# A change to a kernel

A Trainium2 kernel in raw Bass. Each change is traced through the code before it is run; then its result is given, and at the end why.

## The inputs

From the reference program:

~~~python
D_MODEL = 1024
BATCH = 1
SEQ = 512
DEPTH = 2
CHUNK = 64
EPS = 1e-6
ROPE_THETA = 10000.0
A_WIDTH = 512
A_GROUPS = 4
A_GROUP_DIM = A_WIDTH // A_GROUPS
A_BLOCK = 128
B_HEADS = 4
B_HEAD_DIM = 128
B_WIDTH = B_HEADS * B_HEAD_DIM
IDX_HEADS = 8
IDX_DIM = 64
TOPK_MAX = 256
Q_BLOCK = 128
SPLIT_SIZES = (A_WIDTH, A_WIDTH, A_WIDTH,
               B_WIDTH, B_WIDTH, B_WIDTH, B_WIDTH,
               IDX_HEADS * IDX_DIM, IDX_DIM, IDX_HEADS,
               D_MODEL, D_MODEL)
IN_WIDTH = sum(SPLIT_SIZES)
kernel_name = "hybrid_gmlp_dsa_gated_trunk"
_drawn_inputs = setup_inputs
def setup_inputs(seed: int = 0) -> dict:
    key = jax.random.key(seed)
    ks = jax.random.split(key, 16)
    f32 = jnp.float32
    nrm = lambda k, shape, scale: jax.random.normal(k, shape, f32) * scale
    return {
        "x": jax.random.normal(ks[0], (BATCH, SEQ, D_MODEL), f32),
        "norm_g": 1.0 + nrm(ks[1], (DEPTH, D_MODEL), 0.02),
        "w_in": nrm(ks[2], (DEPTH, D_MODEL, IN_WIDTH), D_MODEL ** -0.5),
        "gate_b": nrm(ks[3], (DEPTH, 2, D_MODEL), 0.02),
        "a_ln_g": 1.0 + nrm(ks[4], (DEPTH, A_WIDTH), 0.02),
        "a_ln_b": nrm(ks[5], (DEPTH, A_WIDTH), 0.02),
        "a_ws": nrm(ks[6], (DEPTH, A_GROUPS, A_BLOCK, A_BLOCK), A_BLOCK ** -0.5),
        "a_bs": 1.0 + nrm(ks[7], (DEPTH, A_GROUPS, A_BLOCK), 0.02),
        "q_norm_g": 1.0 + nrm(ks[8], (DEPTH, B_HEAD_DIM), 0.02),
        "k_norm_g": 1.0 + nrm(ks[9], (DEPTH, B_HEAD_DIM), 0.02),
        "w_oa": nrm(ks[10], (DEPTH, A_WIDTH, D_MODEL), A_WIDTH ** -0.5),
        "w_ob": nrm(ks[11], (DEPTH, B_WIDTH, D_MODEL), B_WIDTH ** -0.5),
        "w_out": nrm(ks[12], (DEPTH, D_MODEL, D_MODEL), D_MODEL ** -0.5),
    }
def setup_inputs(seed=0):
    import zlib
    import numpy as np
    out = dict(_drawn_inputs(seed))
    spreads = {}
    factors = {'norm_g': 3.473,
     'gate_b': 8.0,
     'a_ln_g': 8.0,
     'a_ln_b': 8.0,
     'a_bs': 8.0,
     'q_norm_g': 8.0,
     'k_norm_g': 8.0}
    for name, (base, spread) in spreads.items():
        noise = np.random.default_rng([zlib.crc32(name.encode()), seed]).standard_normal(out[name].shape)
        drawn = base * np.exp(spread * noise) if base else spread * noise
        out[name] = __import__('jax').numpy.asarray(drawn.astype(out[name].dtype))
    for name, factor in factors.items():
        out[name] = (out[name] * factor).astype(out[name].dtype)
    return out
~~~

## The kernel

This version passes the check below. Parts that the changes do not touch are left out, as marked.

~~~python
from contextlib import ExitStack
import concourse.bass as bass
import numpy as np
from concourse import mybir
from concourse.alu_op_type import AluOpType as ALU
F32 = mybir.dt.float32
F32R = mybir.dt.float32r
ACT = mybir.ActivationFunctionType
AX = mybir.AxisListType
P = 128
DEPTH, SEQ, D = 2, 512, 1024
CHUNK = 64
EPS = 1e-6
ROPE_THETA = 10000.0
A_WIDTH, A_GROUPS = 512, 4
HEADS, DH = 4, 128
IH, ID = 8, 64
TOPK = min(256, SEQ // 4)
SPLITS = dict(u=A_WIDTH, va=A_WIDTH, za=A_WIDTH, q=HEADS * DH, k=HEADS * DH, vb=HEADS * DH, zb=HEADS * DH,
              iq=IH * ID, ik=ID, iw=IH, ga=D, gb=D)
COL = dict(zip(SPLITS, np.cumsum([0] + list(SPLITS.values())[:-1]).tolist()))
IN_WIDTH = sum(SPLITS.values())
TILES = SEQ // P
ORDER = [1, 0, 3, 2]
assert TOPK >= P
KD = D // P
W512 = 512
SMALL = ID + IH
INDEX = IH * ID + SMALL
ROT_I = (IH + 1) * ID
ATT_SCALE = DH ** -0.5
IDX_SCALE = ID ** -0.5 * IH ** -0.5
FILL = -(2.0 ** 126)
TAKEN = -(2.0 ** 127)
SILU_HALF = 0.5
GROUPS = [
    ("iq", "w_in", COL["iq"], 4), ("k", "w_in", COL["k"], 4), ("q", "w_in", COL["q"], 4),
    ("vb", "w_in", COL["vb"], 4), ("va", "w_in", COL["va"], 4), ("u", "w_in", COL["u"], 4),
    ("zb", "w_in", COL["zb"], 4), ("za", "w_in", COL["za"], 4),
    ("ga", "w_in", COL["ga"], 4), ("ga", "w_in", COL["ga"] + W512, 4),
    ("oa", "w_oa", 0, 8),
    ("gb", "w_in", COL["gb"], 4), ("gb", "w_in", COL["gb"] + W512, 4),
    ("ob", "w_ob", 0, 8),
    ("out", "w_out", 0, 14),
]
N_PARAMS = 5
TOKEN_MAJOR = {"iq", "k", "q", "vb", "va", "out"}
FIRST_JOB = np.cumsum([0] + [g[3] for g in GROUPS]).tolist()
NJOBS = FIRST_JOB[-1]
NQ = 4
RAW = 4
WARM_UP = 20
GBANKS = 3
PRODUCTS = ["a11", "a12", "s5", "s6", "s3", "s4", "a22"]
W_BLOCK = {"a11": (0, 0), "a12": (1, 0), "s5": (0, 1), "s6": (1, 1), "s3": (1, 1), "s4": (0, 1), "a22": (1, 0)}
W_ADDS = {"s5", "s3", "s4", "a22"}
W_HOME = {"a11": (0, 0), "a12": (0, 1), "s5": (1, 0), "s6": (1, 1), "s3": (0, 0), "s4": (1, 0), "a22": (1, 1)}
SUM_BANK = {"a11": (2, 1), "a12": (7, 3), "s5": (5, 6), "s6": (5, 6), "s3": (2, 1), "s4": (2, 1), "a22": (2, 1)}
OPENS = {"a11", "a12", "s5"}
GOES_TO = {"a11": (0, 0, 1), "a12": (0, 0, 1), "s5": (1, 1, -1), "s6": (0, 1, -1), "s3": (0, 1, -1), "s4": (1, 1, -1),
           "a22": (1, 0, 1)}
HALF_K = KD // 2
OUT_G = len(GROUPS) - 1
OUT_U = OUT_G * NQ
UNITS = OUT_U + 2 * len(PRODUCTS)
LATE_UNITS = [0, 1, 3, 4, 5, 6, 7, 8, 9, 10]
S6_JOB, S3_JOB, S4_JOB, BOTTOM_JOB = 3, 5, 7, 8
def jobs_of(name):
    return [FIRST_JOB[g] + j for g in range(len(GROUPS)) if GROUPS[g][0] == name for j in range(GROUPS[g][3])]
JOB_IQ, JOB_K, JOB_Q, JOB_VB, JOB_VA, JOB_U, JOB_ZB, JOB_ZA, JOB_GA, JOB_OA, JOB_GB, JOB_OB, JOB_OUT = (
    jobs_of(n) for n in ("iq", "k", "q", "vb", "va", "u", "zb", "za", "ga", "oa", "gb", "ob", "out"))
PLAIN = JOB_OUT[0]
BANK_USES = [sum(n % GBANKS == b for n in range(PLAIN)) + (b > 0) for b in range(GBANKS)]
def job_of(name, pos):
    return PLAIN + 2 * PRODUCTS.index(name) + pos
def tiles_of_job(n):
    i, pos = divmod(n - PLAIN, 2)
    name = PRODUCTS[i]
    low, half, sign = GOES_TO[name]
    return name, pos, 2 * low + 1 - pos, half, sign
TILE_DONE = {t: max(n - PLAIN + 1 for n in JOB_OUT if tiles_of_job(n)[2] == t) for t in range(TILES)}
assert [TILE_DONE[t] for t in ORDER] == [9, 10, 13, 14]
AFTER_QI = {JOB_IQ[t] + 2: t for t in range(TILES)}
AFTER_K = {JOB_K[t] + 2: t for t in range(TILES)}
AFTER_Q = {JOB_Q[t] + 2: t for t in range(TILES)}
IDX_STEPS = [(b, h) for b in range(1, TILES) for h in range(IH)]
AFTER_IDX = {6 + n // 2: [n - n % 2, n - n % 2 + 1] for n in range(len(IDX_STEPS))}
AFTER_WS = JOB_VA[2]
LN_TILES = {JOB_ZB[0]: [0, 1], JOB_ZB[1]: [2, 3]}
AFTER_MIX = {JOB_ZB[3]: [0, 1], JOB_ZA[0]: [2, 3]}
ATT_STEPS = [(h, b) for b in range(TILES) for h in range(HEADS)]
_slots = list(range(JOB_ZA[2], JOB_GA[-1] + 1)) + JOB_OA[1::2] + JOB_GB
AFTER_ATT = {_slots[i]: i for i in range(len(ATT_STEPS) + 2)}
SPLIT_YB = {JOB_GB[4]: [0, 1], JOB_GB[5]: [2], JOB_GB[6]: [3]}
assert min(SPLIT_YB) > max(AFTER_ATT)
X_AFTER = {2: [1], 3: [2], 4: [3]}
ROUNDS = TOPK // 8
TOPK_SLOTS = {10: [(1, 1)], 11: [(1, 1)], 12: [(1, 2)], 13: [(1, 2)], 14: [(1, 2)], 15: [(1, 3)], 16: [(1, 3)],
              17: [(1, 2)], 18: [(2, 3)], 19: [(2, 3)], 20: [(2, 3)], 21: [(2, 3)], 22: [(2, 3)],
              23: [(2, 1), (3, 2)], 28: [(3, 2)], 29: [(3, 1)], **{s: [(3, 1)] for s in range(32, 43)}}
class Signal:
    def __init__(self, ctx, nc, name, per_layer, seeded=True):
        self.sem, self.per = ctx.enter_context(nc.semaphore(name)), per_layer
        self.seeded = seeded
    def at(self, layer, n):
        return layer * self.per + (self.per if self.seeded else 0) + n
class Steps:
    def __init__(self, ctx, nc, name):
        self.sem, self.n, self.waited = ctx.enter_context(nc.semaphore(name)), 0, 0
    def link(self, engine, instruction):
        self.mark(instruction)
        self.join(engine)
    def mark(self, instruction):
        self.n += 1
        instruction.then_inc(self.sem, 1)
    def join(self, engine):
        if self.n > self.waited:
            engine.wait_ge(self.sem, self.n)
            self.waited = self.n
    def end_layer(self, engine):
        self.join(engine)
        engine.sem_clear(self.sem)
        self.n = self.waited = 0
def trunk(nc, x, norm_g, w_in, gate_b, a_ln_g, a_ln_b, a_ws, a_bs, q_norm_g, k_norm_g, w_oa, w_ob, w_out,
          ident, rope_cs, out):
    ctx = ExitStack()
    with ctx:
        def sb(name, shape, dt=F32, keep=ctx):
            return keep.enter_context(nc.sbuf_tensor(name, shape, dt))
        w_hi1 = sb("w_hi1", [P, KD, W512], F32R)
        with ExitStack() as early:
            index_hi = sb("index_hi", [P, KD, INDEX], F32R, keep=early)
            s_raw = sb("s_raw", [P, KD, SMALL], keep=early)
        w_hi0 = sb("w_hi0", [P, KD, W512], F32R)
        with ExitStack() as early:
# ... lines 136 to 138 left out
            with ExitStack() as inner:
                s4_hl = sb("s4_hl", [P, 2, HALF_K, SEQ // 2], F32R, keep=inner)
            with ExitStack() as inner:
                qi_t = sb("qi_t", [P, 2, IH // 2, SEQ - P], F32R, keep=inner)
                ki_hi = sb("ki_hi", [P, SEQ], F32R, keep=inner)
                ki_lo = sb("ki_lo", [P, SEQ], F32R, keep=inner)
        g_a = sb("g_a", [P, KD, SEQ])
# ... lines 146 to 164 left out
        with ExitStack() as early:
            norm_bc = sb("norm_bc", [P, D], keep=early)
            lng_bc = sb("lng_bc", [P, A_WIDTH], keep=early)
            lnb_bc = sb("lnb_bc", [P, A_WIDTH], keep=early)
# ... lines 169 to 209 left out
        bank = [ctx.enter_context(nc.psum_tensor(f"bank{i}", [P, W512], F32)) for i in range(8)]
        def sig(name, per, seeded=True):
            return Signal(ctx, nc, name, per, seeded)
        s_x0 = [ctx.enter_context(nc.semaphore(f"x_in{t}")) for t in range(TILES)]
        s_small_in = sig("small_weights_in", 16, False)
        s_norm0 = ctx.enter_context(nc.semaphore("first_norm_in"))
        s_norm = ctx.enter_context(nc.semaphore("second_norm_in"))
# ... lines 217 to 219 left out
        s_wraw = [ctx.enter_context(nc.semaphore(f"weights_raw{i}")) for i in range(RAW)]
        s_wadd = [ctx.enter_context(nc.semaphore(f"weights_added{i}")) for i in range(RAW)]
        s_whi = sig("weights_hi", UNITS)
        s_wlo = sig("weights_lo", UNITS)
        s_shi = sig("small_weights_hi", 1)
        s_slo = sig("small_weights_lo", 1)
        s_init = ctx.enter_context(nc.semaphore("tiles_initialised"))
# ... lines 227 to 263 left out
        s_ma = sig("branch_a_gated", KD)
        s_sum = sig("branches_added", KD)
        s_mhi = sig("merged_pair_hi", KD // 2)
        s_mlo = sig("merged_pair_lo", KD // 2)
        s_bhi = sig("merged_bottom_hi", 1)
        s_blo = sig("merged_bottom_lo", 1)
        s_qk = sig("scores", len(ATT_STEPS))
        s_max = sig("score_max", len(ATT_STEPS))
# ... lines 272 to 280 left out
        s_res = sig("residual_added", len(JOB_OUT))
        s_s5 = sig("s5_pair_made", HALF_K // 2)
        s_s5hi = sig("s5_pair_hi_written", HALF_K // 2)
        s_s5lo = sig("s5_pair_lo_written", HALF_K // 2)
        s_s6 = sig("s6_s3_made", 1)
        s_s4 = sig("s4_made", 1)
        s_shi3 = sig("s6_s3_s4_hi_written", 3)
        s_slo3 = sig("s6_s3_s4_lo_written", 3)
        s_out = ctx.enter_context(nc.semaphore("out_stored"))
        s_stash = sig("x_stashed_tiles_01", 16, False)
        s_stash2 = sig("x_stashed_tiles_23", 16, False)
        s_eye = ctx.enter_context(nc.semaphore("identity_in"))
        vec = Steps(ctx, nc, "vector_steps")
        act_ = Steps(ctx, nc, "scalar_steps")
        poo = Steps(ctx, nc, "gpsimd_steps")
        def seed(engine, *signals):
            for s in signals:
                engine.sem_inc(s.sem, s.per)
        block = ctx.enter_context(nc.Block())
        def block_cols(b):
            at = sum(P * (c + 1) for c in range(1, b))
            return slice(at, at + P * (b + 1))
        def weights(g):
            if g == 0:
                return index_hi[:, :, 0:W512], index_lo[:, :, 0:W512]
            return (w_hi1[:], w_lo1[:]) if g % 2 else (w_hi0[:], w_lo0[:])
        def slot_free(layer, g):
            if g >= 2:
                return s_job.at(layer, FIRST_JOB[g - 1])
            return s_job.at(layer, (job_of("s3", 1) + 1 if g == 0 else NJOBS) - NJOBS)
        def raw_slot(layer, u):
            return (layer * UNITS + u) % RAW
        def landed(layer, u):
            slot = raw_slot(layer, u)
            before = [(k, v) for k in range(layer + 1) for v in range(UNITS if k < layer else u + 1)
                      if raw_slot(k, v) == slot and unit_adds(v) == unit_adds(u)]
            return (s_wadd if unit_adds(u) else s_wraw)[slot], 16 * len(before)
        def unit_adds(u):
            return u >= OUT_U and PRODUCTS[(u - OUT_U) // 2] in W_ADDS
        def out_weights(layer, u):
            name, part = PRODUCTS[(u - OUT_U) // 2], (u - OUT_U) % 2
            low, half = W_BLOCK[name]
            row = low * HALF_K * P + 2 * part * P
            return w_out[layer:layer + 1, row:row + 2 * P, half * W512:(half + 1) * W512] \
                .rearrange("a (k p) n -> p (a k) n", p=P)
        def out_home(name):
            region, upper = W_HOME[name]
            k = slice(HALF_K * upper, HALF_K * upper + HALF_K)
            return ((w_hi1, w_lo1) if region else (w_hi0, w_lo0)), k
        def home(layer, u):
            if u < OUT_U:
                g, qt = divmod(u, NQ)
                return [w[:, 2 * qt:2 * qt + 2] for w in weights(g)], slot_free(layer, g)
            i, part = divmod(u - OUT_U, 2)
            name = PRODUCTS[i]
            pair, k = out_home(name)
            used = dict(a11=FIRST_JOB[OUT_G - 1], a12=FIRST_JOB[OUT_G - 1], s5=PLAIN, s6=PLAIN, s3=job_of("a11", 1) + 1,
                        s4=job_of("s5", 1) + 1, a22=job_of("s6", 1) + 1)[name]
            return [w[:, k.start + 2 * part:k.start + 2 * part + 2] for w in pair], s_job.at(layer, used)
        def small_view(tile, s):
            return tile[:, 2 * s:2 * s + 2].rearrange("p a (b q) -> p (a b) q", b=2)
        def top(tile, k=slice(0, HALF_K)):
            return tile[:, k, 0:SEQ // 2]
        def bottom(tile, k=slice(0, HALF_K)):
            return tile[:, k, SEQ // 2:SEQ]
        def left_operand(name):
            upper = slice(HALF_K, KD)
            return {"a11": (top(h_hi), top(h_lo)), "a12": (top(h_hi, upper), top(h_lo, upper)),
                    "a22": (bottom(h_hi, upper), bottom(h_lo, upper)), "s5": (bottom(h_hi), bottom(h_lo)),
                    "s6": (small_view(yb_hi, 0), small_view(yb_lo, 0)),
                    "s3": (small_view(yb_hi, 1), small_view(yb_lo, 1)),
                    "s4": (s4_hl[:, 0], s4_hl[:, 1])}[name]
        s4_raw = t_half[:].rearrange("p a (b q) -> p (a b) q", b=2)
        SUMS = ["s6", "s3", "s4"]
        def raw_sum(name):
            return {"s6": top(g_b, slice(HALF_K, KD)), "s3": top(g_b), "s4": s4_raw}[name]
        def quarters_in(j, engine):
            g = next(i for i in range(len(GROUPS)) if FIRST_JOB[i] <= j < FIRST_JOB[i + 1])
            if g == OUT_G:
                return [OUT_U + 4 + i for i, job in enumerate(LATE_UNITS) if job == j - PLAIN]
            slots = [0, 1, 2, 2] if GROUPS[g][3] == NQ else dict(scalar=[0, 1, 2, 3], vector=[1, 2, 4, 5])[engine]
            return [NQ * (g + 1) + qt for qt in range(NQ) if slots[qt] == j - FIRST_JOB[g]]
        @block.sync
        def _(sp):
            def x_in(i):
                t = ORDER[i]
                sp.dma_start(x_sb[:, t, :], x[t * P:(t + 1) * P, :]).then_inc(s_x0[i], 16)
            x_in(0)
            for layer in range(DEPTH):
                for u in range(UNITS):
                    g, qt = divmod(u, NQ)
                    if layer == 0:
                        for i in X_AFTER.get(u, []):
                            x_in(i)
                    if unit_adds(u):
                        continue
                    if layer > 0 or u >= RAW:
                        sp.wait_ge(s_wlo.sem, s_wlo.at(layer, u - RAW + 1))
                    slot = raw_slot(layer, u)
                    if u >= OUT_U:
                        part = out_weights(layer, u)
                    else:
                        name, matrix, col, _ = GROUPS[g]
                        src = dict(w_in=w_in, w_oa=w_oa, w_ob=w_ob)[matrix][layer:layer + 1]
                        if matrix in ("w_oa", "w_ob"):
                            part = src[:, qt * P:(qt + 1) * P, :].rearrange("a p (c n) -> (a p) c n", c=2)
                        else:
                            part = src[:, 2 * qt * P:(2 * qt + 2) * P, col:col + W512] \
                                .rearrange("a (k p) n -> p (a k) n", p=P)
                    sp.dma_start(w_raw[:, slot], part).then_inc(s_wraw[slot], 16)
            for name in ("a12", "s3", "s4", "a22"):
                for pos in range(2):
                    n = job_of(name, pos)
                    _, _, t, half, _ = tiles_of_job(n)
                    cols = slice(half * W512, (half + 1) * W512)
                    sp.wait_ge(s_res.sem, s_res.at(DEPTH - 1, n - PLAIN + 1))
                    sp.dma_start(out[t * P:(t + 1) * P, cols], x_sb[:, t, cols]).then_inc(s_out, 16)
            sp.wait_ge(s_out, 16 * 2 * TILES)
        @block.gpsimd
        def _(pool):
            seed(pool, s_xg, s_cos)
            for layer in range(DEPTH):
                l = slice(layer, layer + 1)
                pool.wait_ge(s_mlo.sem, s_mlo.at(layer, 0))
                pool.wait_ge(s_blo.sem, s_blo.at(layer, 0))
                pool.wait_ge(s_s5lo.sem, s_s5lo.at(layer, 0))
                pool.wait_ge(s_slo3.sem, s_slo3.at(layer, 0))
                if layer:
                    pool.dma_start(norm_bc[:], norm_g[layer]).then_inc(s_norm, 16)
                pool.dma_start(s_raw[:], w_in[l, :, COL["ik"]:COL["ik"] + SMALL]
                               .rearrange("a (k p) n -> p (a k) n", p=P)).then_inc(s_small_in.sem, 16)
                pool.wait_ge(s_xn.sem, s_xn.at(layer, 1))
                pool.dma_start(rope[:], rope_cs).then_inc(s_rope.sem, 16)
                for dst, src in ((kg_bc, k_norm_g), (qg_bc, q_norm_g)):
                    pool.dma_start(dst[:], src[l].to_broadcast([P, dst.shape[1]])).then_inc(s_kq.sem, 16)
                parameters = [
                    (lng_bc, a_ln_g[l].to_broadcast([P, A_WIDTH])),
                    (lnb_bc, a_ln_b[l].to_broadcast([P, A_WIDTH])),
                    (bs_bc, a_bs[l].rearrange("a (g i) -> a g i", g=A_GROUPS).to_broadcast([P, A_GROUPS, P])),
                    (ws_raw, a_ws[l].rearrange("a g i j -> i (a g) j")),
                    (gate_raw, gate_b[l].rearrange("a p c -> (a p) c"))]
                pool.wait_ge(s_xn.sem, s_xn.at(layer, 2))
                pool.wait_ge(s_res.sem, s_res.at(layer, 0))
                for t in range(TILES):
                    pool.wait_ge(s_x0[t], 16)
                stash = out.rearrange("(t p) d -> p t d", p=P)
                pool.dma_start(stash[:, 0:2], x_sb[:, 0:2]).then_inc(s_stash.sem, 16)
                pool.wait_ge(s_kq.sem, s_kq.at(layer, 32))
                pool.wait_ge(s_rope.sem, s_rope.at(layer, 16))
                def times_cos(n, tile, heads, dim, cos):
                    pool.wait_ge(s_rot.sem, s_rot.at(layer, n))
                    nc.gpsimd.tensor_tensor(
                        rope_a[:, 0:heads * dim].rearrange("p (h d) -> p h d", h=2 * heads),
                        tile.rearrange("p (h d) -> p h d", h=2 * heads),
                        cos.unsqueeze(1).to_broadcast([P, 2 * heads, dim // 2]), ALU.mult).then_inc(s_cos.sem, 1)
                for n in range(TILES):
                    pool.wait_ge(s_stage.sem, s_stage.at(layer, n + 1))
                    b = ORDER[n]
                    first = 0 if b else IH
                    times_cos(n, stage[:, n % 2, first * ID:ROT_I], IH + 1 - first, ID, ci[:, b])
                for n in range(2 * TILES):
                    g_bc = kg_bc if n < TILES else qg_bc
                    tile = stage[:, (TILES + n) % 2, 0:HEADS * DH].rearrange("p (h d) -> p h d", h=HEADS)
                    pool.wait_ge(s_rinv.sem, s_rinv.at(layer, n + 1))
                    poo.link(pool, nc.gpsimd.tensor_tensor(
                        tile, tile, rstd[:, HEADS * n:HEADS * n + HEADS].unsqueeze(2).to_broadcast([P, HEADS, DH]),
                        ALU.mult))
                    nc.gpsimd.tensor_tensor(tile, tile, g_bc[:].unsqueeze(1).to_broadcast([P, HEADS, DH]),
                                            ALU.mult).then_inc(s_xg.sem, 1)
                    pool.wait_ge(s_xg.sem, s_xg.at(layer, n + 1))
                    times_cos(TILES + n, stage[:, (TILES + n) % 2, 0:HEADS * DH], HEADS, DH, cq[:, n % TILES])
                    if n == 0:
                        pool.dma_start(stash[:, 2:4], x_sb[:, 2:4]).then_inc(s_stash2.sem, 16)
                    if n < N_PARAMS:
                        dst, src = parameters[n]
                        pool.dma_start(dst[:], src).then_inc(s_par.sem, 16)
                pool.wait_ge(s_yblo.sem, s_yblo.at(layer, HEADS))
                pool.wait_ge(s_stash.sem, s_stash.at(layer, 16))
                pool.wait_ge(s_stash2.sem, s_stash2.at(layer, 16))
                pool.dma_start(x_sb[:], out.rearrange("(t p) d -> p t d", p=P)).then_inc(s_xback.sem, 16)
                for u in range(OUT_U, UNITS):
                    if unit_adds(u):
                        slot = raw_slot(layer, u)
                        pool.wait_ge(s_wlo.sem, s_wlo.at(layer, u - RAW + 1))
                        pool.dma_start(w_raw[:, slot], out_weights(layer, u), accum_op=ALU.add) \
                            .then_inc(s_wadd[slot], 16)
                poo.end_layer(pool)
        @block.tensor
        def _(pe):
            seed(pe, s_job, s_xt, s_rott, s_idxp, s_wst, s_mix, s_qk, s_pt, s_pv)
            pe.wait_ge(s_eye, 16)
            def transpose_x(layer, t):
                pe.wait_ge(s_xn.sem, s_xn.at(layer, t + 1))
                if t >= 2:
                    pe.wait_ge(s_hlo.sem, s_hlo.at(layer, 2 * (t - 1)))
                for half in range(2):
                    dst = bank[3 + 2 * (t % 2) + half]
                    for k in range(4):
                        kk = 4 * half + k
                        last = nc.tensor.transpose(dst[:, k * P:(k + 1) * P], xn[:, t % 2, kk * P:(kk + 1) * P], eye[:])
                    last.then_inc(s_xt.sem, 1)
            def transpose_rotated(layer, n):
                pe.wait_ge(s_rot.sem, s_rot.at(layer, n + 1))
                if n == 0:
                    pe.wait_ge(s_hlo.sem, s_hlo.at(layer, 2 * TILES))
                else:
                    pe.wait_ge(s_rotc.sem, s_rotc.at(layer, n))
                if 1 <= n <= TILES:
                    pe.wait_ge(s_ilo.sem, s_ilo.at(layer, n))
                index = n < TILES
                for c in range(0 if index and ORDER[n] == 0 else 4):
                    last = nc.tensor.transpose(bank[5][:, c * P:(c + 1) * P], rot[:, c * P:(c + 1) * P], eye[:])
                if index:
                    last = nc.tensor.transpose(bank[6][:, 0:P], rot[:, IH * ID:IH * ID + 2 * ID], eye[:])
                last.then_inc(s_rott.sem, 1)
            def index_logits(layer, n):
                b, h = IDX_STEPS[n]
                if n < 2:
                    pe.wait_ge(s_ilo.sem, s_ilo.at(layer, TILES))
                else:
                    pe.wait_ge(s_relu.sem, s_relu.at(layer, n - 1))
                dst, q = bank[3 + n % 2][:, 0:P * (b + 1)], qi_t[:, h % 2, h // 2, (b - 1) * P:b * P]
                nc.tensor.matmul(dst, q, ki_lo[:, 0:P * (b + 1)], start=True, stop=False)
                nc.tensor.matmul(dst, q, ki_hi[:, 0:P * (b + 1)], start=False, stop=True).then_inc(s_idxp.sem, 1)
            def transpose_ws(layer):
                pe.wait_ge(s_par.sem, s_par.at(layer, 16 * N_PARAMS))
                pe.wait_ge(s_rotc.sem, s_rotc.at(layer, 3 * TILES))
                for g in range(A_GROUPS):
                    last = nc.tensor.transpose(bank[5][:, g * P:(g + 1) * P], ws_raw[:, g], eye[:])
                last.then_inc(s_wst.sem, 1)
            def mix(layer, g):
                if g == 0:
                    pe.wait_ge(s_ln.sem, s_ln.at(layer, TILES))
                    pe.wait_ge(s_wsc.sem, s_wsc.at(layer, 1))
                    pe.wait_ge(s_wsz.sem, s_wsz.at(layer, 1))
                    pe.wait_ge(s_relu.sem, s_relu.at(layer, len(IDX_STEPS)))
                for n in range(TILES):
                    last = nc.tensor.matmul(bank[3 + g][:, n * P:(n + 1) * P], v_a[:, n, g * P:(g + 1) * P],
                                            ws_t[:, g], start=True, stop=True)
                last.then_inc(s_mix.sem, 1)
            def attend(layer, i):
                if i >= 2:
                    h, b = ATT_STEPS[i - 2]
                    pe.wait_ge(s_ptc.sem, s_ptc.at(layer, i - 1))
                    if h == 0 and b:
                        pe.wait_ge(s_yb.sem, s_yb.at(layer, b))
                    for c in range(b + 1):
                        last = nc.tensor.matmul(bank[7][:, h * P:(h + 1) * P], v_b[:, c, h * DH:(h + 1) * DH],
                                                probs_t[:, c * P:(c + 1) * P], start=(c == 0), stop=(c == b))
                    last.then_inc(s_pv.sem, 1)
                if 1 <= i <= len(ATT_STEPS):
                    h, b = ATT_STEPS[i - 1]
                    pe.wait_ge(s_prob.sem, s_prob.at(layer, i))
                    if i >= 2:
                        pe.wait_ge(s_ptc.sem, s_ptc.at(layer, i - 1))
                    for c in range(b + 1):
                        last = nc.tensor.transpose(bank[5][:, c * P:(c + 1) * P],
                                                   probs[:, (i - 1) % 2, c * P:(c + 1) * P], eye[:])
                    last.then_inc(s_pt.sem, 1)
                if i < len(ATT_STEPS):
                    h, b = ATT_STEPS[i]
                    if i == 0:
                        pe.wait_ge(s_um.sem, s_um.at(layer, A_GROUPS))
                    if i >= 2:
                        pe.wait_ge(s_max.sem, s_max.at(layer, i - 1))
                    nc.tensor.matmul(bank[3 + i % 2][:, 0:P * (b + 1)], q_t[:, h, b * P:(b + 1) * P],
                                     k_t[:, h, 0:P * (b + 1)], start=True, stop=True).then_inc(s_qk.sem, 1)
            def three_pass(dst, pairs, ready=None):
                for n, (s_h, s_l, m_h, m_l) in enumerate(pairs):
                    if ready:
                        ready(n)
                    nc.tensor.matmul(dst, s_h, m_l, start=(n == 0), stop=False)
                    nc.tensor.matmul(dst, s_l, m_h, start=False, stop=False)
                    last = nc.tensor.matmul(dst, s_h, m_h, start=False, stop=(n == len(pairs) - 1))
                return last
            def out_job(layer, n):
                name, pos, t, half, _ = tiles_of_job(n)
                dst = bank[SUM_BANK[name][pos]]
                tok = slice((1 - pos) * P, (2 - pos) * P)
                if name == "a11":
                    b = SUM_BANK[name][pos]
                    pe.wait_ge(s_free[b].sem, s_free[b].at(layer, BANK_USES[b] - 1))
                elif name == "a12":
                    pe.wait_ge(s_yb.sem, s_yb.at(layer, TILES))
                elif name != "s5":
                    before = dict(s6="s5", s3="a11", s4="s3", a22="s4")[name]
                    pe.wait_ge(s_res.sem, s_res.at(layer, job_of(before, pos) - PLAIN + 1))
                (w_hi, w_lo), w_k = out_home(name)
                a_hi, a_lo = left_operand(name)
                for k in range(HALF_K):
                    if pos == 0 and k % 2 == 0:
                        pe.wait_ge(s_wlo.sem, s_wlo.at(layer, OUT_U + 2 * PRODUCTS.index(name) + k // 2 + 1))
                    if name == "a11":
                        pe.wait_ge(s_mlo.sem, s_mlo.at(layer, k // 2 + 1))
                    elif name == "a12":
                        pe.wait_ge(s_mlo.sem, s_mlo.at(layer, (HALF_K + k) // 2 + 1))
                    elif name == "s5":
                        pe.wait_ge(s_s5lo.sem, s_s5lo.at(layer, k // 2 + 1))
                    elif name == "a22":
                        pe.wait_ge(s_blo.sem, s_blo.at(layer, 1))
                    elif name in SUMS and k == 0:
                        pe.wait_ge(s_slo3.sem, s_slo3.at(layer, SUMS.index(name) + 1))
                    wk, first = w_k.start + k, k == 0 and name in OPENS
                    nc.tensor.matmul(dst[:], a_hi[:, k, tok], w_lo[:, wk], start=first, stop=False, skip_group_check=True)
                    nc.tensor.matmul(dst[:], a_lo[:, k, tok], w_hi[:, wk], start=False, stop=False, skip_group_check=True)
                    last = nc.tensor.matmul(dst[:], a_hi[:, k, tok], w_hi[:, wk], start=False, stop=(k == HALF_K - 1),
                                            skip_group_check=True)
                last.then_inc(s_job.sem, 1)
            def job(layer, g, j):
# ... lines 590 to 602 left out
                    def ready(k):
                        if j == 0:
                            pe.wait_ge(s_wlo.sem, s_wlo.at(layer, NQ * g + k + 1))
                            pe.wait_ge(done.sem, done.at(layer, k + 1))
                else:
# ... lines 608 to 614 left out
                    def ready(k):
                        if j == 0 and k % 2 == 0:
                            pe.wait_ge(s_wlo.sem, s_wlo.at(layer, NQ * g + k // 2 + 1))
                last = three_pass(dst[:], pairs, ready)
                last.then_inc(s_job.sem, 1)
            def index_job(layer, t):
                tok, half = slice(ORDER[t] * P, (ORDER[t] + 1) * P), INDEX // 2
                pe.wait_ge(s_free[t % GBANKS].sem, s_free[t % GBANKS].at(layer, t // GBANKS))
                def products(dst, first, k, width=half):
                    for n, (h, w) in enumerate(((h_hi, index_lo), (h_lo, index_hi), (h_hi, index_hi))):
                        last = nc.tensor.matmul(dst[:, 0:width], h[:, k, tok], w[:, k, first:first + width],
                                                start=(k == 0 and n == 0), stop=(k == KD - 1 and n == 2))
                    return last
                if ORDER[t] == 0:
                    for k in range(KD):
                        if k % (KD // 2) == 0:
                            pe.wait_ge(s_hlo.sem, s_hlo.at(layer, 2 * t + k // (KD // 2) + 1))
                        if k == KD // 2 and t + 1 < TILES:
                            transpose_x(layer, t + 1)
                        last = products(bank[t % GBANKS], IH * ID, k, SMALL)
                    last.then_inc(s_job.sem, 1)
                    return
                for ks in ((range(KD // 2), range(KD // 2, KD)) if t == 0 else (range(KD),)):
                    for k in ks:
                        if k % (KD // 2) == 0:
                            pe.wait_ge(s_hlo.sem, s_hlo.at(layer, 2 * t + k // (KD // 2) + 1))
                        if k == KD // 2 and t + 1 < TILES and (t or not layer):
                            transpose_x(layer, t + 1)
                        if t == 0 and k % 2 == 0:
                            pe.wait_ge(s_wlo.sem, s_wlo.at(layer, k // 2 + 1))
                        products(bank[t % GBANKS], 0, k)
# ... lines 646 to 648 left out
                    for k in ks:
                        if t == 2 and k == KD // 2:
                            transpose_rotated(layer, 0)
                        last = products(bank[7], half, k)
# ... lines 653 to 655 left out
            transpose_x(0, 0)
            for layer in range(DEPTH):
                for g in range(len(GROUPS)):
                    for j in range(GROUPS[g][3]):
                        n = FIRST_JOB[g] + j
                        if n >= NJOBS - 2 and layer + 1 < DEPTH:
                            transpose_x(layer + 1, n - NJOBS + 2)
                        if g == 0:
# ... lines 664 to 683 left out
        def _(act):
            seed(act, s_whi, s_shi, s_xstd, s_hhi, s_small, s_stage, s_rotc, s_relu, s_va, s_u, s_wsc,
                 s_lnstd, s_tanh, s_yahi, s_ga, s_gb, s_mhi, s_exp, s_ptc, s_ybhi, s_bhi, s_s5hi, s_shi3, *s_free)
            act.dma_start(eye[:], ident).then_inc(s_eye, 16)
            act.dma_start(norm_bc[:], norm_g[0]).then_inc(s_norm0, 16)
            nc.scalar.preload_act_table(ACT.Sqrt)
            def rounded(layer, u):
                (hi, _), free = home(layer, u)
                sem, value = landed(layer, u)
                act.wait_ge(sem, value)
                act.wait_ge(s_job.sem, free)
                nc.scalar.activation(hi, w_raw[:, raw_slot(layer, u)], ACT.Copy).then_inc(s_whi.sem, 1)
            def merged_hi(layer, pair):
                act.wait_ge(s_sum.sem, s_sum.at(layer, 2 * pair + 2))
                k = slice(2 * pair, 2 * pair + 2)
                nc.scalar.activation(top(h_hi, k), top(g_b, k), ACT.Copy, scale=0.5).then_inc(s_mhi.sem, 1)
            def bottom_hi(layer):
                k = slice(HALF_K, KD)
                act.wait_ge(s_sum.sem, s_sum.at(layer, KD))
                nc.scalar.activation(bottom(h_hi, k), bottom(g_b, k), ACT.Copy, scale=0.5).then_inc(s_bhi.sem, 1)
            def s5_rounded(layer, pair):
                act.wait_ge(s_s5.sem, s_s5.at(layer, pair + 1))
                k = slice(2 * pair, 2 * pair + 2)
                nc.scalar.activation(bottom(h_hi, k), bottom(g_b, k), ACT.Copy, scale=0.5).then_inc(s_s5hi.sem, 1)
            def sum_rounded(layer, name):
                if name == "s6":
                    act.wait_ge(s_s6.sem, s_s6.at(layer, 1))
                    act.wait_ge(s_job.sem, s_job.at(layer, JOB_OB[-1] + 1))
                if name == "s4":
                    act.wait_ge(s_s4.sem, s_s4.at(layer, 1))
                nc.scalar.activation(left_operand(name)[0], raw_sum(name), ACT.Copy,
                                     scale=-0.5 if name == "s3" else 0.5).then_inc(s_shi3.sem, 1)
            def root(layer, dst, src, scale=1.0):
                return nc.scalar.activation(dst, src, ACT.Sqrt, bias=eps[:], scale=scale)
            def head_std(layer, n, src):
                c = HEADS * n
                for h in range(HEADS):
                    act_.mark(nc.scalar.activation(bank[7][:, h * DH:(h + 1) * DH], src[:, h * DH:(h + 1) * DH], ACT.Square,
                                                   scale=DH ** -0.5, accum_out=ms[:, c + h:c + h + 1]))
                act_.join(act)
                act_.mark(root(layer, std[:, c:c + HEADS], ms[:, c:c + HEADS]))
            def evacuate(layer, n):
# ... lines 726 to 729 left out
                if n in JOB_IQ:
# ... lines 731 to 734 left out
                    if ORDER[t] == 0:
                        act_.mark(nc.scalar.activation(stage[:, t % 2, IH * ID:INDEX], src[:, 0:SMALL], ACT.Copy))
                    else:
                        half = INDEX // 2
# ... lines 739 to 809 left out
            def beside(layer, n):
# ... lines 811 to 828 left out
                if n in AFTER_ATT:
                    i = AFTER_ATT[n]
                    if i >= 1 and i <= len(ATT_STEPS):
                        b = ATT_STEPS[i - 1][1]
                        w = P * (b + 1)
# ... lines 834 to 866 left out
            def x_std(layer, t):
                c = 2 * TILES * HEADS + t
                act.wait_ge(s_res.sem, s_res.at(layer, TILE_DONE[ORDER[t]] - len(JOB_OUT)))
                act.wait_ge(s_x0[t], 16)
                if t == 0:
                    act.wait_ge(s_max.sem, s_max.at(layer, 0))
                act_.link(act, nc.scalar.activation(score[:, 0:D], x_sb[:, ORDER[t]], ACT.Square, scale=D ** -0.5,
                                                    accum_out=ms[:, c:c + 1]))
                root(layer, std[:, c:c + 1], ms[:, c:c + 1]).then_inc(s_xstd.sem, 1)
            def h_rounded(layer, t):
                used = job_of("s3", 1) if ORDER[t] < TILES // 2 else JOB_OUT[-1]
                act.wait_ge(s_job.sem, s_job.at(layer, used + 1 - NJOBS))
                for half in range(2):
                    act.wait_ge(s_xt.sem, s_xt.at(layer, 2 * t + half + 1))
                    nc.scalar.activation(h_hi[:, 4 * half:4 * half + 4, ORDER[t] * P:(ORDER[t] + 1) * P],
                                         bank[3 + 2 * (t % 2) + half][:].rearrange("p (c q) -> p c q", c=4),
                                         ACT.Copy).then_inc(s_hhi.sem, 1)
            act.wait_ge(s_init, 1)
            x_std(0, 0)
            for layer in range(DEPTH):
                if layer == 0:
                    rounded(layer, 0)
                    h_rounded(layer, 0)
                    rounded(layer, 1)
                    x_std(layer, 1)
                act.wait_ge(s_small_in.sem, s_small_in.at(layer, 16))
                nc.scalar.activation(index_hi[:, :, W512:INDEX], s_raw[:], ACT.Copy).then_inc(s_shi.sem, 1)
                if layer == 0:
                    rounded(layer, 2)
# ... lines 896 to 899 left out
                for n in range(NJOBS):
                    if n + 1 < TILES and (n or not layer):
                        h_rounded(layer, n + 1)
                    for u in quarters_in(n, "scalar"):
# ... lines 904 to 909 left out
                    beside(layer, n)
                    if layer + 1 < DEPTH:
                        if n == JOB_OUT[9]:
                            nc.scalar.preload_act_table(ACT.Sqrt)
# ... lines 914 to 927 left out
        def _(dve):
            seed(dve, s_wlo, s_slo, s_ilo, s_ghalf, s_xn, s_hlo, s_rinv, s_rot, s_idx, s_wsz, s_lnv, s_ln, s_um, s_zused,
                 s_ya, s_yalo, s_ma, s_sum, s_mlo, s_max, s_prob, s_yb, s_yblo, s_res, s_blo, s_s5, s_s5lo, s_s6, s_s4, s_slo3)
            vec.mark(nc.vector.memset(diag[:], 0.0))
            vec.join(dve)
# ... lines 933 to 937 left out
            def remainder(layer, u):
                dve.wait_ge(s_whi.sem, s_whi.at(layer, u + 1))
                (hi, lo), _ = home(layer, u)
                nc.vector.tensor_tensor(lo, w_raw[:, raw_slot(layer, u)], hi.bitcast(F32), ALU.subtract) \
                    .then_inc(s_wlo.sem, 1)
            def rotate(layer, n, dst, tile, heads, dim, sin):
                w, half = heads * dim, dim // 2
                src = tile[:, 0:w].rearrange("p (h d) -> p h d", h=heads)
                b = rope_b[:, 0:w].rearrange("p (h d) -> p h d", h=heads)
                first, second, sine = slice(0, half), slice(half, dim), sin.unsqueeze(1).to_broadcast([P, heads, half])
                vec.mark(nc.vector.scalar_tensor_tensor(b[:, :, first], src[:, :, second], -1.0, sine, ALU.mult, ALU.mult))
                vec.mark(nc.vector.tensor_tensor(b[:, :, second], src[:, :, first], sine, ALU.mult))
                vec.join(dve)
                dve.wait_ge(s_cos.sem, s_cos.at(layer, n + 1))
                return nc.vector.tensor_tensor(dst, rope_a[:, 0:w], rope_b[:, 0:w], ALU.add)
# ... lines 953 to 970 left out
            def index_remainder(layer, t):
                dve.wait_ge(s_rotc.sem, s_rotc.at(layer, t + 1))
                b = ORDER[t]
                four, col = bank[5][:].rearrange("p (c q) -> p c q", c=4), slice((b - 1) * P, b * P)
                for odd in range(2 if b else 0):
                    part, other = (slice(ID * o, ID * o + ID) for o in (odd, 1 - odd))
                    vec.mark(nc.vector.tensor_tensor(qi_t[other, odd, :, col], four[part],
                                                     qi_t[part, odd, :, col].bitcast(F32), ALU.subtract))
                col = slice(b * P, (b + 1) * P)
                vec.link(dve, nc.vector.tensor_tensor(ki_lo[:, col], bank[6][:, 0:P], ki_hi[:, col].bitcast(F32),
                                                      ALU.subtract))
                dve.sem_inc(s_ilo.sem, 1)
# ... lines 983 to 997 left out
            def topk_round(b, r):
                s = score[:, block_cols(b)]
                vec.link(dve, nc.vector.max(top8[:], s))
                vec.link(dve, nc.vector.match_replace(s, top8[:], s, TAKEN))
                if r == ROUNDS - 1:
                    vec.link(dve, nc.vector.tensor_scalar(s, s, TAKEN, FILL, ALU.not_equal, ALU.mult))
            def attention_scale(layer, i):
                w = P * (ATT_STEPS[i][1] + 1)
                dve.wait_ge(s_exp.sem, s_exp.at(layer, i + 1))
                vec.link(dve, nc.vector.reciprocal(row_inv[:, i:i + 1], row_sum[:, i:i + 1]))
                nc.vector.tensor_scalar(probs[:, i % 2, 0:w], probs[:, i % 2, 0:w], row_inv[:, i:i + 1], None,
                                        ALU.mult).then_inc(s_prob.sem, 1)
            def attention_max(layer, i):
                b = ATT_STEPS[i][1]
                w = P * (b + 1)
                mask = score[:, block_cols(b)] if b else diag[:]
                dve.wait_ge(s_qk.sem, s_qk.at(layer, i + 1))
                if i >= 2:
                    dve.wait_ge(s_pt.sem, s_pt.at(layer, i - 1))
                vec.link(dve, nc.vector.tensor_tensor_reduce(
                    out=probs[:, i % 2, 0:w], in0=bank[3 + i % 2][:, 0:w], in1=mask, scale=1.0, scalar=2 * FILL,
                    op0=ALU.add, op1=ALU.max, accum_out=row_max[:, i:i + 1]))
                nc.vector.tensor_scalar(neg_max[:, i:i + 1], row_max[:, i:i + 1], -ATT_SCALE, None,
                                        ALU.mult).then_inc(s_max.sem, 1)
            def merged_lo(layer, pair):
                k = slice(2 * pair, 2 * pair + 2)
                dve.wait_ge(s_mhi.sem, s_mhi.at(layer, pair + 1))
                nc.vector.scalar_tensor_tensor(top(h_lo, k), top(g_b, k), 0.5, top(h_hi, k).bitcast(F32),
                                               ALU.mult, ALU.subtract).then_inc(s_mlo.sem, 1)
            def bottom_lo(layer):
                k = slice(HALF_K, KD)
                dve.wait_ge(s_bhi.sem, s_bhi.at(layer, 1))
                nc.vector.scalar_tensor_tensor(bottom(h_lo, k), bottom(g_b, k), 0.5, bottom(h_hi, k).bitcast(F32),
                                               ALU.mult, ALU.subtract).then_inc(s_blo.sem, 1)
            def s4_sum(layer):
                dve.wait_ge(s_sum.sem, s_sum.at(layer, HALF_K))
                nc.vector.tensor_tensor(s4_raw, top(g_b), bottom(g_b), ALU.subtract).then_inc(s_s4.sem, 1)
            def s5_sum(layer, pair):
                k, d = (slice(first + 2 * pair, first + 2 * pair + 2) for first in (0, HALF_K))
                dve.wait_ge(s_s4.sem, s_s4.at(layer, 1))
                dve.wait_ge(s_sum.sem, s_sum.at(layer, HALF_K + 2 * pair + 2))
                nc.vector.tensor_tensor(bottom(g_b, k), bottom(g_b, d), bottom(g_b, k), ALU.subtract) \
                    .then_inc(s_s5.sem, 1)
            def s3_s6_sums(layer):
                upper = slice(HALF_K, KD)
                dve.wait_ge(s_s5.sem, s_s5.at(layer, HALF_K // 2))
                dve.wait_ge(s_mlo.sem, s_mlo.at(layer, KD // 2))
                vec.link(dve, nc.vector.tensor_tensor(top(g_b), bottom(g_b), top(g_b), ALU.add))
                nc.vector.tensor_tensor(top(g_b, upper), top(g_b), top(g_b, upper), ALU.subtract) \
                    .then_inc(s_s6.sem, 1)
            def s5_remainder(layer, pair):
                k = slice(2 * pair, 2 * pair + 2)
                dve.wait_ge(s_s5hi.sem, s_s5hi.at(layer, pair + 1))
                nc.vector.scalar_tensor_tensor(bottom(h_lo, k), bottom(g_b, k), 0.5, bottom(h_hi, k).bitcast(F32),
                                               ALU.mult, ALU.subtract).then_inc(s_s5lo.sem, 1)
            def sum_remainder(layer, name):
                hi, lo = left_operand(name)
                dve.wait_ge(s_shi3.sem, s_shi3.at(layer, SUMS.index(name) + 1))
                nc.vector.scalar_tensor_tensor(lo, raw_sum(name), -0.5 if name == "s3" else 0.5, hi.bitcast(F32),
                                               ALU.mult, ALU.subtract).then_inc(s_slo3.sem, 1)
            def evacuate(layer, n):
                src, free = bank[n % GBANKS], s_free[n % GBANKS]
# ... lines 1060 to 1100 left out
                elif n in JOB_OB:
# ... lines 1102 to 1105 left out
                    dve.sem_inc(free.sem, 1)
                    nc.vector.tensor_tensor(g_b[:, d], g_b[:, d], g_a[:, d], ALU.add).then_inc(s_sum.sem, 1)
                    if d >= 2 and d % 2 == 0:
                        merged_lo(layer, d // 2 - 1)
                    if d == HALF_K - 1:
                        s4_sum(layer)
                    if d == KD - 2:
# ... lines 1113 to 1130 left out
            def ln_apply(layer, t):
                tile = v_a[:, t]
                vec.link(dve, nc.vector.tensor_scalar(tile, tile, mv[:, t, 0:1], ln_rstd[:, t:t + 1],
                                                      ALU.subtract, ALU.mult))
                vec.link(dve, nc.vector.tensor_tensor(tile, tile, lng_bc[:], ALU.mult))
                nc.vector.tensor_tensor(tile, tile, lnb_bc[:], ALU.add).then_inc(s_ln.sem, 1)
            def beside(layer, n):
# ... lines 1138 to 1163 left out
                if n in AFTER_ATT:
                    i = AFTER_ATT[n]
                    if i < len(ATT_STEPS):
                        attention_max(layer, i)
                    if i >= 2 and ATT_STEPS[i - 2][0] == HEADS - 1:
                        b = ATT_STEPS[i - 2][1]
                        dve.wait_ge(s_pv.sem, s_pv.at(layer, i - 1))
# ... lines 1171 to 1179 left out
            def x_normalised(layer, t):
                c = 2 * TILES * HEADS + t
                dve.wait_ge(s_xstd.sem, s_xstd.at(layer, t + 1))
                vec.link(dve, nc.vector.reciprocal(rstd[:, c:c + 1], std[:, c:c + 1]))
                if t >= 2:
                    dve.wait_ge(s_xt.sem, s_xt.at(layer, 2 * (t - 1)))
                nc.vector.scalar_tensor_tensor(xn[:, t % 2], x_sb[:, ORDER[t]], rstd[:, c:c + 1], norm_bc[:],
                                               ALU.mult, ALU.mult).then_inc(s_xn.sem, 1)
            def h_remainder(layer, t):
                for half in range(2):
                    dve.wait_ge(s_hhi.sem, s_hhi.at(layer, 2 * t + half + 1))
                    dst = slice(4 * half, 4 * half + 4), slice(ORDER[t] * P, (ORDER[t] + 1) * P)
                    nc.vector.tensor_tensor(h_lo[:, dst[0], dst[1]],
                                            bank[3 + 2 * (t % 2) + half][:].rearrange("p (c q) -> p c q", c=4),
                                            h_hi[:, dst[0], dst[1]].bitcast(F32), ALU.subtract) \
                        .then_inc(s_hlo.sem, 1)
            def first_tile(layer):
                dve.wait_ge(s_norm if layer else s_norm0, 16)
                x_normalised(layer, 0)
            first_tile(0)
            for layer in range(DEPTH):
                if layer == 0:
                    remainder(layer, 0)
                    h_remainder(layer, 0)
                    remainder(layer, 1)
                dve.wait_ge(s_shi.sem, s_shi.at(layer, 1))
                nc.vector.tensor_tensor(index_lo[:, :, W512:INDEX], s_raw[:], index_hi[:, :, W512:INDEX].bitcast(F32),
                                        ALU.subtract).then_inc(s_slo.sem, 1)
                if layer == 0:
# ... lines 1209 to 1212 left out
                def topk(n):
                    for b, count in TOPK_SLOTS.get(n, []):
                        for _ in range(count):
                            topk_round(b, done[b])
                            done[b] += 1
                for n in range(NJOBS):
                    if n + 1 < TILES and (n or not layer):
                        h_remainder(layer, n + 1)
                    if n + 2 < TILES:
# ... lines 1222 to 1236 left out
                    if n == JOB_OUT[BOTTOM_JOB]:
                        bottom_lo(layer)
                    if n >= 1 and n - 1 in JOB_IQ + JOB_K + JOB_Q:
                        rotated(layer, n - 1)
                    if layer + 1 < DEPTH:
                        if n == JOB_OUT[10]:
                            first_tile(layer + 1)
# ... lines 1244 to 1261 left out
def rope_tables(dim):
    inv = (ROPE_THETA ** (-np.arange(0, dim, 2, dtype=np.float64) / dim)).astype(np.float32)
    ang = np.arange(SEQ, dtype=np.float32)[:, None] * inv[None, :]
    cos, sin = np.cos(ang), np.sin(ang)
    lay = lambda a: a.reshape(TILES, P, dim // 2).transpose(1, 0, 2)
    return lay(cos), lay(sin)
def kernel(x, norm_g, w_in, gate_b, a_ln_g, a_ln_b, a_ws, a_bs, q_norm_g, k_norm_g, w_oa, w_ob, w_out):
    import concourse.bacc as bacc
    from concourse.bass_utils import run_bass_kernel_spmd
    gate = np.asarray(gate_b).reshape(DEPTH, 2, KD, P).transpose(0, 3, 1, 2).reshape(DEPTH, P, 2 * KD)
    norm_g = np.broadcast_to(np.asarray(norm_g)[:, None, :], (DEPTH, P, D))
    arrays = dict(x=np.asarray(x).reshape(SEQ, D), norm_g=norm_g, w_in=w_in, gate_b=gate, a_ln_g=a_ln_g,
                  a_ln_b=a_ln_b, a_ws=a_ws, a_bs=np.asarray(a_bs).reshape(DEPTH, A_GROUPS * P), q_norm_g=q_norm_g,
                  k_norm_g=k_norm_g, w_oa=w_oa, w_ob=w_ob, w_out=w_out, ident=np.eye(P, dtype=np.float32),
                  rope_cs=np.concatenate([*rope_tables(DH), *rope_tables(ID)], axis=2))
    arrays = {k: np.ascontiguousarray(v) for k, v in arrays.items()}
    nc = bacc.Bacc("TRN2", target_bir_lowering=False, num_devices=1)
    aps = {k: nc.dram_tensor(f"in_{k}", v.shape, F32, kind="ExternalInput").ap() for k, v in arrays.items()}
    out = nc.dram_tensor("out", (SEQ, D), F32, kind="ExternalOutput").ap()
# ... lines 1281 to 1284 left out
~~~

## The check

Each version is built for the chip and then run in the instruction-level simulator with its race detector on. The run must end, and the outputs must be finite and agree with the reference within bounds. A version can fail by a data race, a semaphore race, a deadlock, NaN or inf, wrong values, a read of memory that it has not written, or a refusal by the build. The simulator fills memory that was never written with NaN and refuses most reads of bytes that still belong to an earlier tile.

## Change 1, to the kernel above

~~~diff
--- before.py
+++ after.py
@@ -399,16 +399,13 @@
         @block.gpsimd
         def _(pool):
             seed(pool, s_xg, s_cos)
+            def small_weights(layer):
+                pool.dma_start(s_raw[:], w_in[layer:layer + 1, :, COL["ik"]:COL["ik"] + SMALL]
+                               .rearrange("a (k p) n -> p (a k) n", p=P)).then_inc(s_small_in.sem, 16)
             for layer in range(DEPTH):
                 l = slice(layer, layer + 1)
-                pool.wait_ge(s_mlo.sem, s_mlo.at(layer, 0))
-                pool.wait_ge(s_blo.sem, s_blo.at(layer, 0))
-                pool.wait_ge(s_s5lo.sem, s_s5lo.at(layer, 0))
-                pool.wait_ge(s_slo3.sem, s_slo3.at(layer, 0))
-                if layer:
-                    pool.dma_start(norm_bc[:], norm_g[layer]).then_inc(s_norm, 16)
-                pool.dma_start(s_raw[:], w_in[l, :, COL["ik"]:COL["ik"] + SMALL]
-                               .rearrange("a (k p) n -> p (a k) n", p=P)).then_inc(s_small_in.sem, 16)
+                if layer == 0:
+                    small_weights(0)
                 pool.wait_ge(s_xn.sem, s_xn.at(layer, 1))
                 pool.dma_start(rope[:], rope_cs).then_inc(s_rope.sem, 16)
                 for dst, src in ((kg_bc, k_norm_g), (qg_bc, q_norm_g)):
@@ -458,7 +455,13 @@
                 pool.wait_ge(s_stash.sem, s_stash.at(layer, 16))
                 pool.wait_ge(s_stash2.sem, s_stash2.at(layer, 16))
                 pool.dma_start(x_sb[:], out.rearrange("(t p) d -> p t d", p=P)).then_inc(s_xback.sem, 16)
+                if layer + 1 < DEPTH:
+                    small_weights(layer + 1)
                 for u in range(OUT_U, UNITS):
+                    if u == UNITS - 2 and layer + 1 < DEPTH:
+                        pool.wait_ge(s_s5lo.sem, s_s5lo.at(layer, HALF_K // 2))
+                        pool.wait_ge(s_slo3.sem, s_slo3.at(layer, 2))
+                        pool.dma_start(norm_bc[:], norm_g[layer + 1]).then_inc(s_norm, 16)
                     if unit_adds(u):
                         slot = raw_slot(layer, u)
                         pool.wait_ge(s_wlo.sem, s_wlo.at(layer, u - RAW + 1))
~~~

### Trace

1. The diff, in order.
- Top of the Pool block: the `s_raw` load becomes a helper `small_weights(layer)`, still adding 16 to `s_small_in`.
- Layer start: four waits go (`s_mlo`, `s_blo`, `s_s5lo`, `s_slo3`, each `.at(layer, 0)`), with the `norm_bc` load (`s_norm`) and the per-layer `s_raw` load. Layer 0 still loads `s_raw` there.
- Layer end: after the `x_sb` reload is issued, `small_weights(layer + 1)` is issued. At `u == UNITS - 2`, two new waits (`s_s5lo` at 2, `s_slo3` at 2) precede the `norm_bc` load of the next layer.

2. Layer 0 start. `.at(0, 0)` for a seeded signal equals its seed, so at layer 0 the four removed waits only waited for the DVE's seed increments. The layer 0 load of `s_raw` still goes out at once and ACT waits `s_small_in.at(0, 16)` = 16 before reading it. Nothing else has used those bytes by then in the printed code. This part closes. At layer 1, however, `.at(1, 0)` meant that all of layer 0's `merged_lo`, `bottom_lo`, `s5_remainder` and `sum_remainder` work had finished. Those were the guards of both loads.

3. Semaphore counts. `s_small_in` is unseeded with 16 per layer: the load for layer 1 brings it to 32, and ACT waits `at(1, 16)` = 32. The layer 0 load has landed long before, since ACT waited for 16 on the path to everything later. `s_norm` receives one increment of 16, in layer 0, and `first_tile(1)` waits for 16. Both counts hold.

4. Whose bytes does `s_raw` share? The opening allocations give it. Let B be the offset after `w_hi1`. In the first `early` block `index_hi` is 8 * 584 * 4 = 18688 bytes, B to B+18688, and `s_raw` is 8 * 72 * 4 = 2304 bytes, B+18688 to B+20992. That block closes, so its space is reused. `w_hi0` is 8 * 512 * 4 = 16384 bytes, B to B+16384. A second `early` block (with `qi_t`, `ki_hi`, `s4_hl` and three lines left out) opens and closes, and then `g_a`, 8 * 512 * 4 = 16384 bytes, takes B+16384 to B+32768. The left-out lines 136 to 138 sit inside the closed block and do not move `g_a`. So `s_raw` lies at bytes 2304 to 4608 of `g_a`. One `g_a[:, d]` row is 2048 bytes: `s_raw` covers all but the first 256 bytes of `g_a[:, 1]` and the first 512 bytes of `g_a[:, 2]`.

5. Is `g_a` dead when the moved load is issued? Job numbers: ten groups of 4 give 40, so `JOB_OA` is 40 to 47, `JOB_GB` 48 to 55, `JOB_OB` 56 to 63, `JOB_OUT` 64 to 77. The printed reader is in the DVE's `evacuate` for `JOB_OB`: `nc.vector.tensor_tensor(g_b[:, d], g_b[:, d], g_a[:, d], ALU.add).then_inc(s_sum.sem, 1)`. The operands at risk, d = 1 and d = 2, are read at about jobs 57 and 58, after their products finish on the PE.

6. What does Pool wait for before the moved load? The lines are `pool.wait_ge(s_yblo.sem, s_yblo.at(layer, HEADS))`, `s_stash` at 16, `s_stash2` at 16, then the `x_sb` DMA, then `small_weights(1)`. The stash DMAs were issued early in the layer. `SPLIT_YB = {JOB_GB[4]: [0, 1], JOB_GB[5]: [2], JOB_GB[6]: [3]}` puts the last split of `yb` at job 54. `s_yblo` therefore reaches its target around job 54 or 55, before job 56. None of these signals comes from the `JOB_OB` evacuation.

7. Could another edge hold the DMA back? The preceding `x_sb` reload is on the same queue, but Pool does not wait on `s_xback` here. The Trainium skill's DMA page says that two DMAs are not ordered by sharing a queue, and that the order an author has is a wait on the completion semaphore; even a finished `x_sb` reload would say nothing about `g_a`. Could the DVE instead have read `g_a[:, 1]` before signalling `s_yblo`? No: its add sits in `evacuate` for `JOB_OB`, and those jobs multiply by the split `yb`. The `s_raw` write and the `g_a[:, 1]`, `g_a[:, 2]` reads are unordered, and the natural timing puts the write first or alongside: the load is issued around job 54 while the reads come a few jobs later. Layer 0 takes this path, since `layer + 1 < DEPTH` holds.

8. Were the removed waits what ordered it? Yes. The old load at layer 1 waited `s_mlo.at(1, 0)`, all merged pairs of layer 0. The last pair needs `s_sum` at `2 * pair + 2` = 8 through `merged_hi`, so all eight `g_a` adds had completed. The new `s_s5lo` and `s_slo3` waits stand after `small_weights(1)` and guard only `norm_bc`.

9. The `norm_bc` load. It is issued at u = 68, after the waits for both s5 remainders and for the s6 and s3 remainders. `s3_s6_sums` itself waits for `s_mlo` at 4, so the merged pairs are covered. The `bottom_lo` remainder at job 72 is not covered; whether `norm_bc` shares the upper rows of `g_b` rests on lines 169 to 209, which are left out. Its 4096 bytes would touch only rows 0 and 1 if it starts where `g_b` does. This is not decidable from the print, and the finding does not need it.

10. Deadlock at the new waits. `s_slo3` at 2 is produced from the s6 and s3 sums, scheduled at `S6_JOB` 3 and `S3_JOB` 5 of the out group. By the printed definitions they need earlier sums and `JOB_OB`, not the a22 weights that Pool loads at u = 68 and 69. The s5 remainders do not need them either. The s3 and s4 weight loads, u = 64 to 67, are issued before the new waits. No cycle appears.

11. Weighing. The layer 1 `s_raw` load writes bytes 2304 to 4608 of `g_a` while the layer 0 branch adds still have to read rows 1 and 2, and no semaphore chain connects them. Raw weights would replace gated branch values, but the race detector meets the unordered accesses first. The forecast is a data race on `s_raw` against `g_a`.

Verdict before the run: it fails with a data race (chance of passing: 4 in 100).

### Result

The version failed with a data race.

~~~text
RaceCondition: Single-core race (core 0)
READ(g_a) without proper synchronization with prior op WRITE(s_raw) that updates small_weights_in to 32, but this READ only waited on small_weights_in >= 16. The prior op is SDMA packets on SWDGE queue 0 (qPoolDynamic) engines 0,1,2,3,4,5,6,7,8,9,10,11,12,13,14,15 (#12 on engine 0).
Prior Instruction I-413 :  PL DMACopy out=[dt.float32@s_raw_set:[[576, 128], [72, 8], [1, 72]]] in=[dt.float32@in_w_in_set+6369280:[[6216, 128], [795648, 8], [1, 72]]] queue=qPoolDynamic mode=Copy oob_is_err=True cce_op=AluOpType.bypass single_packet=False ant_dge_precooked=False  update:S[small_weights_in]+=16
Current Instruction I-7543 : DVE TensorTensor out=[dt.float32@g_b_set+512:[[4096, 128], [1, 512]]] in=[dt.float32@g_b_set+512:[[4096, 128], [1, 512]], dt.float32@g_a_set+512:[[4096, 128], [1, 512]]] op=AluOpType.add  update:S[branches_added]++1
~~~

## Trying a fix

Steps 4 to 8 found it: I-413 is `small_weights(1)`, raising `small_weights_in` to 32; I-7543 reads `g_a` at element 512, row d = 1. Needed: a wait on the DVE's third branch add, covering rows 1 and 2, directly before the load.

~~~diff
--- before.py
+++ after.py
@@ -457,4 +457,5 @@
                 pool.dma_start(x_sb[:], out.rearrange("(t p) d -> p t d", p=P)).then_inc(s_xback.sem, 16)
                 if layer + 1 < DEPTH:
+                    pool.wait_ge(s_sum.sem, s_sum.at(layer, 3))
                     small_weights(layer + 1)
                 for u in range(OUT_U, UNITS):
~~~

Each add increments `s_sum` on completion, so target 8 + 3 = 11 in layer 0 puts the reads of d = 0 to 2 before the write. Those adds need `w_ob` units, which `sp` loads, so holding back Pool's units 60 onward should close no cycle. The main risk is the moved `norm_bc` load: if left-out allocations place it over `t_half` or upper `g_b` rows, its two waits are too few. The early load of `s_raw` seems sound otherwise. Chance of passing: 77 in 100.

The patched version passed the check.

The pass confirms that the wait for three adds cures the race and that no deadlock or second fault shows in the simulator; the patched version was not run on a chip. That the third add is d = 2 rests on the left-out definition of `d`, though `merged_hi`'s count `2 * pair + 2` supports it. The try weighs only `g_a` over the bytes of `s_raw`. Which tensors of the second `early` block also lie there rests on the left-out lines 136 to 138, and only the pass shows no clash with them. The load no longer overlaps those three adds, and Pool's weight loads behind it wait too. The early issue otherwise stays.

## Why change 1 failed

Bytes that two scoped tensors share may be rewritten only after the last read of their old contents. The opening allocations bring this about. Before the change `pool.wait_ge(s_mlo.sem, s_mlo.at(layer, 0))` protected the adds. A chip could be harmed too: nothing in the printed code holds the DMA back until those adds are done, and weights could replace gated values.

The trace in hindsight. The forecast was right. Steps 4 to 8 decided it, and recounting gives the same byte ranges, jobs 56 to 63 and units 64 to 69. The message confirms row 1; it names no access to row 2. Step 6's timing and the part of step 7 about what `JOB_OB` multiplies lean on partly left-out lines, but the message itself shows the missing order. Step 9's doubt about `norm_bc` rested on left-out lines. The patched version keeps that load and its waits, and the checker found no fault there; step 10's finding of no cycle also agrees with that pass.

To carry over. When a load is moved earlier past its old waits, work out which tensors reuse its destination's bytes by adding up the scoped allocations. Then check that some wait before the load, directly or through a chain of waits, still puts it after the last use of those bytes.
